# Reordered tail of the PEER output: final squares, norms, gate scaling, residual add and stores

A Trainium2 kernel in raw Bass, reviewed for correctness before it was run.

## The reference

~~~python
import math
import jax
import jax.numpy as jnp
from jax import lax
import numpy as np
D_MODEL = 1024
BATCH = 1
SEQ = 512
DEPTH = 1
ATTN_HEADS = 8
HEAD_DIM = 64
ATTN_WIDTH = ATTN_HEADS * HEAD_DIM
MOBA_BLOCK = 256
MOBA_TOPK = 3
MOBA_QCHUNK = 128
REL_BUCKETS = 32
REL_MAX_DISTANCE = 2048
GMLP_WIDTH = D_MODEL // 2
GMLP_GROUPS = 8
GMLP_GROUP_DIM = GMLP_WIDTH // GMLP_GROUPS
GMLP_CHUNK = 128
PEER_HEADS = 8
PEER_NKEYS = 128
PEER_EXPERTS = PEER_NKEYS * PEER_NKEYS
PEER_QDIM = 128
PEER_HALF = PEER_QDIM // 2
PEER_TOPK = 16
PEER_TOKCHUNK = 128
IN_WIDTH = 3 * ATTN_WIDTH + 2 * GMLP_WIDTH + 2 * D_MODEL
NORM_EPS = 1e-6
NEG_INF = -1e30
kernel_name = "hybrid_moba_gmlp_peer_block"
def rms_norm(x, g):
    xf = x.astype(jnp.float32)
    y = xf * lax.rsqrt(jnp.mean(xf * xf, axis=-1, keepdims=True) + NORM_EPS)
    return (y * g.astype(jnp.float32)).astype(x.dtype)
def layer_norm(x, g, b):
    xf = x.astype(jnp.float32)
    mu = jnp.mean(xf, axis=-1, keepdims=True)
    xc = xf - mu
    var = jnp.mean(xc * xc, axis=-1, keepdims=True)
    y = xc * lax.rsqrt(var + NORM_EPS) * g.astype(jnp.float32) + b.astype(jnp.float32)
    return y.astype(x.dtype)
def t5_bucket(rel):
    max_exact = REL_BUCKETS // 2
    n = jnp.maximum(rel, 0)
    nf = jnp.maximum(n, max_exact).astype(jnp.float32)
    large = max_exact + (jnp.log(nf / max_exact) / math.log(REL_MAX_DISTANCE / max_exact)
                         * (REL_BUCKETS - max_exact)).astype(jnp.int32)
    large = jnp.minimum(large, REL_BUCKETS - 1)
    return jnp.where(n < max_exact, n, large)
def moba_attention(q, k, v, rel_bias):
    B, S, H, dh = q.shape
    nb = -(-S // MOBA_BLOCK)
    pad = nb * MOBA_BLOCK - S
    q = q.transpose(0, 2, 1, 3)
    k = jnp.pad(k.transpose(0, 2, 1, 3), ((0, 0), (0, 0), (0, pad), (0, 0)))
    v = jnp.pad(v.transpose(0, 2, 1, 3), ((0, 0), (0, 0), (0, pad), (0, 0)))
    kb = k.reshape(B, H, nb, MOBA_BLOCK, dh)
    vb = v.reshape(B, H, nb, MOBA_BLOCK, dh)
    scale = dh ** -0.5
    q_blk = jnp.arange(S) // MOBA_BLOCK
    n_slots = min(MOBA_TOPK, nb - 1)
    if n_slots > 0:
        k_mean = jnp.mean(kb.astype(jnp.float32), axis=3)
        score = jnp.einsum('bhsd,bhnd->bhsn', q.astype(jnp.float32), k_mean)
        fully_past = jnp.arange(nb)[None, :] < q_blk[:, None]
        score = jnp.where(fully_past, score, NEG_INF)
        _, sel = lax.top_k(score, n_slots)
    else:
        sel = jnp.zeros((B, H, S, 0), jnp.int32)
    sel_valid = jnp.arange(n_slots)[None, :] < q_blk[:, None]
    nc = S // MOBA_QCHUNK
    q_c = q.reshape(B, H, nc, MOBA_QCHUNK, dh).transpose(2, 0, 1, 3, 4)
    sel_c = sel.reshape(B, H, nc, MOBA_QCHUNK, n_slots).transpose(2, 0, 1, 3, 4)
    valid_c = sel_valid.reshape(nc, MOBA_QCHUNK, n_slots)
    rb = rel_bias.T.astype(jnp.float32)
    b_ix = jnp.arange(B)[:, None, None]
    h_ix = jnp.arange(H)[None, :, None]
    offs = jnp.arange(MOBA_BLOCK)
    def one_chunk(args):
        qc, selc, validc, ci = args
        q_pos = ci * MOBA_QCHUNK + jnp.arange(MOBA_QCHUNK)
        own = (ci * MOBA_QCHUNK) // MOBA_BLOCK
        k_own = lax.dynamic_index_in_dim(kb, own, axis=2, keepdims=False)
        v_own = lax.dynamic_index_in_dim(vb, own, axis=2, keepdims=False)
        rel = q_pos[:, None] - (own * MOBA_BLOCK + offs)[None, :]
        lg = (jnp.einsum('bhqd,bhkd->bhqk', qc, k_own).astype(jnp.float32) * scale
              + rb[:, t5_bucket(rel)])
        logits = [jnp.where(rel >= 0, lg, NEG_INF)]
        for j in range(n_slots):
            idx = selc[..., j]
            k_j = kb[b_ix, h_ix, idx]
            rel_j = q_pos[:, None] - (idx[..., None] * MOBA_BLOCK + offs)
            lg = (jnp.einsum('bhqd,bhqkd->bhqk', qc, k_j).astype(jnp.float32) * scale
                  + rb[h_ix[..., None], t5_bucket(rel_j)])
            logits.append(jnp.where(validc[:, j][:, None], lg, NEG_INF))
        p = jax.nn.softmax(jnp.concatenate(logits, axis=-1), axis=-1).astype(vb.dtype)
        out = jnp.einsum('bhqk,bhkd->bhqd', p[..., :MOBA_BLOCK], v_own)
        for j in range(n_slots):
            v_j = vb[b_ix, h_ix, selc[..., j]]
            out = out + jnp.einsum('bhqk,bhqkd->bhqd',
                                   p[..., (j + 1) * MOBA_BLOCK:(j + 2) * MOBA_BLOCK], v_j)
        return out
    out = lax.map(one_chunk, (q_c, sel_c, valid_c, jnp.arange(nc)))
    return out.transpose(1, 0, 3, 2, 4).reshape(B, S, H * dh)
def spatial_gating(z_u, z_v, ln_g, ln_b, w_s, b_s):
    B, S, _ = z_u.shape
    u = jax.nn.gelu(z_u)
    v = layer_norm(jax.nn.gelu(z_v), ln_g, ln_b)
    nch = S // GMLP_CHUNK
    vc = v.reshape(B, nch, GMLP_CHUNK, GMLP_GROUPS, GMLP_GROUP_DIM)
    causal = jnp.tril(jnp.ones((GMLP_CHUNK, GMLP_CHUNK), dtype=bool))
    w = jnp.where(causal, w_s, jnp.zeros((), w_s.dtype)).astype(v.dtype)
    mixed = jnp.einsum('gts,bnsgc->bntgc', w, vc) + b_s.T[:, :, None].astype(v.dtype)
    return u * mixed.reshape(B, S, GMLP_WIDTH)
def token_mixing(h, w_in, gmlp_ln_g, gmlp_ln_b, gmlp_w_s, gmlp_b_s, rel_bias,
                 w_branch_attn, w_branch_gmlp, w_out):
    B, S, _ = h.shape
    proj = h @ w_in
    a3 = 3 * ATTN_WIDTH
    cuts = [ATTN_WIDTH, 2 * ATTN_WIDTH, a3, a3 + GMLP_WIDTH, a3 + 2 * GMLP_WIDTH,
            a3 + 2 * GMLP_WIDTH + D_MODEL]
    q, k, v, z_u, z_v, g_attn, g_gmlp = jnp.split(proj, cuts, axis=-1)
    heads = (B, S, ATTN_HEADS, HEAD_DIM)
    y_attn = moba_attention(q.reshape(heads), k.reshape(heads), v.reshape(heads), rel_bias)
    y_gmlp = spatial_gating(z_u, z_v, gmlp_ln_g, gmlp_ln_b, gmlp_w_s, gmlp_b_s)
    merged = (jax.nn.sigmoid(g_attn) * (y_attn @ w_branch_attn)
              + jax.nn.sigmoid(g_gmlp) * (y_gmlp @ w_branch_gmlp))
    return merged @ w_out
def peer_ffn(h, w_query, sub_keys, expert_u, expert_v):
    B, S, D = h.shape
    T = B * S
    x = h.reshape(T, D)
    q = (x @ w_query).reshape(T, PEER_HEADS, 2, PEER_HALF).astype(jnp.float32)
    sk = sub_keys.astype(jnp.float32)
    s1 = jnp.einsum('thd,kd->thk', q[:, :, 0], sk[0])
    s2 = jnp.einsum('thd,kd->thk', q[:, :, 1], sk[1])
    v1, i1 = lax.top_k(s1, PEER_TOPK)
    v2, i2 = lax.top_k(s2, PEER_TOPK)
    cand = (v1[..., :, None] + v2[..., None, :]).reshape(T, PEER_HEADS, PEER_TOPK * PEER_TOPK)
    sc, flat = lax.top_k(cand, PEER_TOPK)
    e = (jnp.take_along_axis(i1, flat // PEER_TOPK, axis=-1) * PEER_NKEYS
         + jnp.take_along_axis(i2, flat % PEER_TOPK, axis=-1))
    g = jax.nn.softmax(sc, axis=-1).astype(h.dtype)
    nchunk = T // PEER_TOKCHUNK
    def one_chunk(args):
        xc, ec, gc = args
        u = expert_u[ec]
        a = jax.nn.gelu(jnp.einsum('cd,chkd->chk', xc, u))
        return jnp.einsum('chk,chkd->cd', gc * a, expert_v[ec])
    out = lax.map(one_chunk, (x.reshape(nchunk, PEER_TOKCHUNK, D),
                              e.reshape(nchunk, PEER_TOKCHUNK, PEER_HEADS, PEER_TOPK),
                              g.reshape(nchunk, PEER_TOKCHUNK, PEER_HEADS, PEER_TOPK)))
    return out.reshape(B, S, D)
def setup_inputs(seed: int = 0) -> dict:
    key = jax.random.key(seed)
    ks = jax.random.split(key, 24)
    f32 = jnp.float32
    L = DEPTH
    def nrm(k, shape, scale):
        return jax.random.normal(k, shape, f32) * scale
    return {
        "x": nrm(ks[0], (BATCH, SEQ, D_MODEL), 1.0),
        "c": nrm(ks[1], (BATCH, D_MODEL), 1.0),
        "ada_w": nrm(ks[2], (L, D_MODEL, 6 * D_MODEL), 0.5 * D_MODEL ** -0.5),
        "ada_b": nrm(ks[3], (L, 6 * D_MODEL), 0.02),
        "pre_g1": 1.0 + nrm(ks[4], (L, D_MODEL), 0.02),
        "post_g1": 1.0 + nrm(ks[5], (L, D_MODEL), 0.02),
        "w_in": nrm(ks[6], (L, D_MODEL, IN_WIDTH), D_MODEL ** -0.5),
        "gmlp_ln_g": 1.0 + nrm(ks[7], (L, GMLP_WIDTH), 0.02),
        "gmlp_ln_b": nrm(ks[8], (L, GMLP_WIDTH), 0.02),
        "gmlp_w_s": nrm(ks[9], (L, GMLP_GROUPS, GMLP_CHUNK, GMLP_CHUNK), GMLP_CHUNK ** -0.5),
        "gmlp_b_s": 1.0 + nrm(ks[10], (L, GMLP_GROUPS, GMLP_CHUNK), 0.02),
        "rel_bias": nrm(ks[11], (REL_BUCKETS, ATTN_HEADS), 0.5),
        "w_branch_attn": nrm(ks[12], (L, ATTN_WIDTH, D_MODEL), ATTN_WIDTH ** -0.5),
        "w_branch_gmlp": nrm(ks[13], (L, GMLP_WIDTH, D_MODEL), GMLP_WIDTH ** -0.5),
        "w_out": nrm(ks[14], (L, D_MODEL, D_MODEL), D_MODEL ** -0.5),
        "pre_g2": 1.0 + nrm(ks[15], (L, D_MODEL), 0.02),
        "post_g2": 1.0 + nrm(ks[16], (L, D_MODEL), 0.02),
        "peer_w_query": nrm(ks[17], (L, D_MODEL, PEER_HEADS * PEER_QDIM), D_MODEL ** -0.5),
        "peer_sub_keys": nrm(ks[18], (L, 2, PEER_NKEYS, PEER_HALF), PEER_HALF ** -0.5),
        "peer_u": nrm(ks[19], (L, PEER_EXPERTS, D_MODEL), D_MODEL ** -0.5),
        "peer_v": nrm(ks[20], (L, PEER_EXPERTS, D_MODEL), D_MODEL ** -0.5),
    }
def reference(x, c, ada_w, ada_b, pre_g1, post_g1, w_in, gmlp_ln_g, gmlp_ln_b,
              gmlp_w_s, gmlp_b_s, rel_bias, w_branch_attn, w_branch_gmlp, w_out,
              pre_g2, post_g2, peer_w_query, peer_sub_keys, peer_u, peer_v):
    cond = jax.nn.silu(c)
    for l in range(DEPTH):
        mod = cond @ ada_w[l] + ada_b[l]
        sh1, sc1, gt1, sh2, sc2, gt2 = jnp.split(mod[:, None, :], 6, axis=-1)
        h = rms_norm(x, pre_g1[l]) * (1.0 + sc1) + sh1
        y = token_mixing(h, w_in[l], gmlp_ln_g[l], gmlp_ln_b[l], gmlp_w_s[l], gmlp_b_s[l],
                         rel_bias, w_branch_attn[l], w_branch_gmlp[l], w_out[l])
        x = x + gt1 * rms_norm(y, post_g1[l])
        h = rms_norm(x, pre_g2[l]) * (1.0 + sc2) + sh2
        y = peer_ffn(h, peer_w_query[l], peer_sub_keys[l], peer_u[l], peer_v[l])
        x = x + gt2 * rms_norm(y, post_g2[l])
    return x
_drawn_inputs = setup_inputs
def setup_inputs(seed=0):
    import zlib
    import numpy as np
    out = dict(_drawn_inputs(seed))
    spreads = {}
    factors = {'gmlp_ln_g': 3.466, 'gmlp_ln_b': 3.648, 'gmlp_b_s': 2.87, 'post_g2': 8.0}
    for name, (base, spread) in spreads.items():
        noise = np.random.default_rng([zlib.crc32(name.encode()), seed]).standard_normal(out[name].shape)
        drawn = base * np.exp(spread * noise) if base else spread * noise
        out[name] = jnp.asarray(drawn.astype(out[name].dtype))
    for name, factor in factors.items():
        out[name] = (out[name] * factor).astype(out[name].dtype)
    return out
~~~

## The kernel before

This version passed the check below.

Parts that the change does not touch are left out, as marked.

~~~python
from contextlib import ExitStack
import math
import numpy as np
import concourse.bass as bass
from concourse import mybir
P = 128
D = 1024
S = 512
NT = S // P
KD = D // P
HALF = 512
H, DH = 8, 64
AW = H * DH
GW = D // 2
G, GD = 8, 64
BUCKETS, MAX_DIST = 32, 2048
PH, NK, QD = 8, 128, 128
TOPK = 16
EPS = 1e-6
NEG = -1e30
LOWEST = -3.0e38
F32 = mybir.dt.float32
F32R = mybir.dt.float32r
U32 = mybir.dt.uint32
ALU = mybir.AluOpType
ACT = mybir.ActivationFunctionType
AX = mybir.AxisListType.X
N_ADA, N_IN = 6 * D // HALF, (3 * AW + 2 * GW + 2 * D) // HALF
ADA_COLS = 4
ADA_ORDER = [0, 2, 1, 3] + list(range(ADA_COLS, N_ADA))
IN_ORDER = [0, 1, 4, 2, 3] + list(range(5, N_IN))
BLOCKS = [("in", b) for b in IN_ORDER] + [(kind, b) for kind in ("branch", "out") for b in range(2)]
SLOT = {block: (n + 1) % 2 for n, block in enumerate(BLOCKS[:N_IN])}
SLOT |= {("branch", 0): 0, ("branch", 1): 1, ("out", 0): 2, ("out", 1): 0}
TURN = {block: sum(SLOT[other] == SLOT[block] for other in BLOCKS[:n]) for n, block in enumerate(BLOCKS)}
RING = 3
PAIRS = [(block, q) for two in (range(2), range(2, 4)) for block in BLOCKS[:2] for q in two] \
    + [(block, q) for block in BLOCKS[2:N_IN + 2] for q in range(4)]
PAIR_NO = {pair: p for p, pair in enumerate(PAIRS)}
THIRD_HI = 18
# ... lines 41 to 53 left out
GRP, XGRP = 4, 2
EXTRA = (1, 3)
PART = 3
ROWS = GRP + XGRP
DT = NT - 1
EX = P // 2
DS = DT * P - EX
STEP = 4
N_STEP = NK // STEP
RUN, AHEAD_AT = 16, 9
N_RUN = NK // RUN
BEGUN = 2
BEGUN_WITH = {61 + 2 * n: (n // 4, n % 4) for n in range(8)}
# ... lines 67 to 81 left out
PIECES = ((0, 3, TOPK), (3, 8, 4), (8, TOPK, 1))
FROM = [sum((i1 - i0) * nj for i0, i1, nj in PIECES[:n]) for n in range(4)]
CANDS = FROM[3]
PAST = FROM[1] // 4 - 3
EARLY = 24
PICKS_WITH = EARLY - 4
OWN, SPLIT = NT - 1, NT - 2
POOL_ROWS = (0, 2, 0, 1)
# ... lines 90 to 104 left out
LATE_COLS = [("col", 1), ("col", 3)]
# ... lines 106 to 114 left out
LOW, HIGH = (0, 1, 2, 3), (4, 5, 6, 7)
# ... lines 116 to 147 left out
BESIDE = [("sc", 2, q) for q in range(4)] + [("pq", 3, f) for f in range(2)] \
    + [("sc", 3, q) for q in range(4)] + [("kT", t) for t in range(1, DT)]
place(BESIDE, range(4))
AHEAD = [(k, part) for k in range(N_RUN) for part in range(4)]
AHEAD_WITH = {}
for _g in range(4, EARLY):
    AHEAD_WITH[_g] = [AHEAD.pop(0) for _ in range(min(len(AHEAD), 1 if _g < 10 else 2))]
AHEAD_OUT = {_g + 1: k for _g in AHEAD_WITH for k, part in AHEAD_WITH[_g] if part == 3}
WITH_GROUP = [("match", 2, 0)] + [("query", 3, n) for n in range(PH)] + [("match", 3, 0)]
NORMS = [(0, t) for t in range(NT)] + [(k, t) for t in range(NT) for k in (1, 2)]
NORM_NO = {norm: n + 1 for n, norm in enumerate(NORMS)}
def build(nc, x, c, ada_w, ada_b, rows_g, w_in, ln_gb, w_s, b_s, rel, w_branch, w_out, w_query, keys,
  u_exp, u_by_key, v_exp, hot, ident_in, anti_in, out):
    bias_dram = nc.dram_tensor("bias_scratch", [H, 2 * S], F32, kind="Internal").ap()
    ctx = ExitStack()
    with ctx:
        def sb(name, shape, dt=F32):
            return ctx.enter_context(nc.sbuf_tensor(name, shape, dt))
        def sem(name):
            return ctx.enter_context(nc.semaphore(name))
# ... lines 168 to 209 left out
        pqT = at("pqT", 24, [P, PH, P])
        acc0 = at("acc0", 28, [P, D])
        skb = at("skb", 32, [P, 2 * NK])
        junk2 = at("junk2", 87.5, [P, D])
        picks = [at(f"picks{t}", kb, [P, 3, P]) for t, kb in enumerate((99.5, 101, 177, 175.5))]
        h2T = at("h2T", 119.5, [P, KD, S])
        wq = at("wq", 135.5, [P, 2, KD, HALF])
        cands = at("cands", 167.5, [P, PH, CANDS])
        top = at("top", 171, [P, 2 * PH, TOPK])
        top_i = at("top_i", 172, [P, 2 * PH, TOPK], U32)
        best = at("best", 173, [P, PH, TOPK])
        shifted = at("shifted", 173.5, [P, 2, P])
        halves_span = [at(f"halves{n}", kb, [P, kbs * 256]) for n, (kb, kbs) in enumerate(((35.5, 8), (167.5, 24), (135.5, 8)))]
        def halves_of(t):
            span = halves_span[(0, 1, 1, 2)[t]]
# ... lines 225 to 227 left out
        starts = at("starts", 102.5, [P, P])
        expd = [at(f"expd{e}", kb, [P, P]) for e, kb in enumerate((91.5, 103, 108.5, 174.5))]
        h2 = [at(f"h2_{t}", kb, [P, D]) for t, kb in enumerate((183.5, 187.5, 183.5))] + [h2_own]
        scores = at("scores", 191.5, [P, 2, PH, 2 * NK])
        early, late = (at(f"lists{e}", kb, [P, 1280]) for e, kb in enumerate((92, 103.5)))
        def places_of(t):
            m = early if t == 0 else late
# ... lines 235 to 248 left out
        gate_by = at("gate_by", 175.5, [P, NK // GRP, ROWS])
        first_hot1 = [at(f"first_hot1_{r}", kb, [P, 4, P]) for r, kb in enumerate((109.5, 111.5))]
        first_hot2 = [at(f"first_hot2_{r}", kb, [P, 4, P]) for r, kb in enumerate((113.5, 115.5))]
        apart = at("apart", 117.5, [P, 4, P])
        late_apart = at("late_apart", 28, [P, 4, P])
        hot1 = [at(f"hot1_{r}", kb, [P, 4, P]) for r, kb in enumerate((163.5, 165.5, 167.5, 169.5))]
        hot2 = [at(f"hot2_{r}", kb, [P, 4, P]) for r, kb in enumerate((24, 26, 171.5, 32))]
        lane_i = at("lane_i", 174.5, [P, P], mybir.dt.int32)
        lane = at("lane", 175, [P, P])
# ... lines 258 to 262 left out
        u_lo = at("u_lo", 145.5, [P, 2, KD, P], F32R)
        v_hi = at("v_hi", 153.5, [P, 2, D], F32R)
        v_lo = at("v_lo", 161.5, [P, 2, D], F32R)
        gel = at("gel", 169.5, [P, 2, DS])
        gated = at("gated", 172.5, [P, 2, DS])
        g_both = at("g_both", 177, [P, 2, DS, 2], F32R)
        u_rows = [at(f"u_rows{s}", 99.5 + 4 * s, [P, D]) for s in range(ROWS)]
        v_rows = [at(f"v_rows{s}", kb, [P, D]) for s, kb in enumerate((0, 4, 8, 12, 123.5, 127.5))]
        x_back = at("x_back", 35.5, [P, NT, D])
        u_early = [at(f"u_early{s}", 4 * s, [P, KD, P]) for s in range(4)]
        a_out = [at(f"a_out{s}", 28 + 1.25 * s, [P, DS]) for s in range(3)]
        a_early = at("a_early", 32.5, [P, DS])
        h2T_kept = at("h2T_kept", 0, [P, KD, DS])
        gel_begun = [at(f"gel_begun{c}", 12 + 1.25 * c, [P, DS]) for c in range(BEGUN)]
        acc_x = at("acc_x", 24, [P, D])
        fold = at("fold", 32, [P, 2, EX])
        y_out = at("y_out", 99.5, [P, DT, D])
        y_parts = at("y_parts", 111.5, [P, D])
        junk3 = at("junk3", 115.5, [P, D])
        tiny = small[:, 224:256]
        idx_u, idx_v = tiny[:, 0:ROWS].bitcast(U32), tiny[:, ROWS:2 * ROWS].bitcast(U32)
        dots, dots_gelu, coef = (tiny[:, n * ROWS:(n + 1) * ROWS] for n in (2, 3, 4))
        y_sq, y_rstd = tiny[:, 0:7], tiny[:, 7:11]
        def y_bank(t, f):
            return (banks[2 * t + f] if t < DT - 1 else banks[6 + f])[:, :]
        def mod(row):
            return gate2[:, :] if row == 5 else mods3[:, row - 2, :]
        def cols(a, n=1):
            return small[:, a:a + n]
        sumsq, ms, rstd = (lambda k, t: cols(4 * k + t)), (lambda k, t: cols(16 + 4 * k + t)), \
            (lambda k, t: cols(32 + 4 * k + t))
        mhalf = cols(48)
        one = cols(49)
        four_picks = small[:, 216:224].rearrange("p (a j) -> p a j", a=2)
        bs = cols(52, G)
        bn, mv = (lambda t: cols(60 + 6 * t, 6)), (lambda t: cols(84 + 2 * t, 2))
        v_ms, v_rstd = (lambda t: cols(92 + t)), (lambda t: cols(96 + t))
        mx, nmx, rsum, rinv = (lambda h, i: cols(100 + 4 * (h % 4) + i)), (lambda h, i: cols(116 + 4 * (h % 4) + i)), \
            (lambda h, i: cols(132 + 4 * (h % 4) + i)), (lambda h, i: cols(148 + 4 * (h % 4) + i))
        ccol, ecol, scol = cols(164, KD), cols(172, KD), cols(180, KD)
        rel_sb = small[0:BUCKETS + 1, 188:188 + H]
        shift_col, scale_col = small[:, 216:224], small[:, 224:232]
# ... lines 305 to 308 left out
        banks = [ctx.enter_context(nc.psum_tensor(f"bank{i}", [P, HALF], F32)) for i in range(8)]
# ... lines 310 to 353 left out
        w_stored = [sem(f"w_stored{i}") for i in range(2)]
        w_upper_stored = sem("w_upper_stored")
        x_saved, x_returned = sem("x_saved"), sem("x_returned")
        u_raw_in, v_raw_in, w_row_in = ([sem(f"{n}{q}") for q in range(STEP)]
                                        for n in ("u_raw_in", "v_raw_in", "w_row_in"))
        u_hi_done, u_lo_done, v_hi_done, v_lo_done, a_full, gel_done, gated_done, g_hi_done, g_lo_done, v_done = (
            sem(n) for n in ("u_hi_done", "u_lo_done", "v_hi_done", "v_lo_done", "a_full", "gel_done",
                             "gated_done", "g_hi_done", "g_lo_done", "v_done"))
        y_full, y_squared, y_normed = sem("y_full"), sem("y_squared"), sem("y_normed")
        h2x_in, ex_ready, ex_in, ex_placed = (sem(n) for n in ("h2x_in", "ex_ready", "ex_in", "ex_placed"))
        fold_ready, parts_copied, folded = sem("fold_ready"), sem("parts_copied"), sem("folded")
        idx_u_set, idx_v_set, u_rows_in, v_rows_in, u_rows_used, v_rows_used = (
            [sem(f"{n}{part}") for part in range(ROWS // PART)]
            for n in ("idx_u_set", "idx_v_set", "u_rows_in", "v_rows_in", "u_rows_used", "v_rows_used"))
        coef_tick, acc_tick = sem("coef_tick"), sem("acc_tick")
        a_early_full, a_copied, a_saved, a_early_in = (
            sem(n) for n in ("a_early_full", "a_copied", "a_saved", "a_early_in"))
        chunks_summed, mods_ready = sem("chunks_summed"), sem("mods_ready")
        out_ready, out_stored = sem("out_ready"), sem("out_stored")
        dve_tick, pool_passed, scores_read = sem("dve_tick"), sem("pool_passed"), sem("scores_read")
        w_dram = nc.dram_tensor("w_scratch", [P, SPLIT, NK, P], F32, kind="Internal").ap()
        x_dram = nc.dram_tensor("x_scratch", [S, D], F32, kind="Internal").ap()
        DS_GROUPS = P // 4
        ALL_GROUPS = DS // 4
        v_rows_by = v_exp.rearrange("(i b) d -> b i d", b=NK)
        class Blocks:
            def __init__(self, array, axis):
                self.array, self.axis = array, axis
            def __getitem__(self, b):
                at_b = slice(b, b + 1) if isinstance(b, int) else bass.ds(b, 1)
                if self.axis == 0:
                    return self.array[at_b].rearrange("o p n -> (o p) n")
                if self.axis == 2:
                    return self.array[:, :, at_b].rearrange("p t o n -> p (t o) n")
                return self.array[:, at_b].rearrange("p o n -> p (o n)")
        a_dram = nc.dram_tensor("a_scratch", [N_RUN, P, DS], F32, kind="Internal").ap()
        u_blocks, v_blocks, w_rows, a_blocks = Blocks(u_by_key, 0), Blocks(v_rows_by, 0), Blocks(w_dram, 2), Blocks(a_dram, 0)
        def early_landed(k):
            return x_in[k % 4], 32 + 16 * (k // 4 + 1)
        def pair_done(eng, p):
# ... lines 394 to 396 left out
            else:
                eng.wait_ge(pairs_used, sum(not jobs_of(r)[2] for r in range(p + 1)))
        def landed(eng, block, halves=(0, 1)):
            for half in halves:
# ... lines 401 to 406 left out
        def ada_landed(eng, b, half):
            r, turn_of = ada_place(ADA_ORDER.index(b))
            eng.wait_ge(ada_in[r][half], 16 * (turn_of + 1))
            return ada_rows(ADA_ORDER.index(b))
        sources = {"ada": ada_w, "in": w_in, "branch": w_branch, "out": w_out}
        def w_src(kind, b):
            return sources[kind][:, b * HALF:(b + 1) * HALF].rearrange("(k p) n -> p k n", p=P)
        block = ctx.enter_context(nc.Block())
        @block.sync
        def _(sp):
# ... lines 417 to 423 left out
            def load(block, half):
# ... lines 425 to 427 left out
                elif block[0] == "out":
                    pair_done(sp, 4 * N_IN - 1)
                rows = slice(4 * half, 4 * half + 4)
                sp.dma_start(ring[:, SLOT[block], rows], w_src(*block)[:, rows]).then_inc(blk_in[SLOT[block]][half], 16)
            def load_ada(b):
                n = ADA_ORDER.index(b)
                r, turn_of = ada_place(n)
                if turn_of:
                    sp.wait_ge(chunks_summed, max(m for m in range(n) if ada_place(m)[0] == r) + 1)
                for half in range(2):
                    rows = slice(4 * half, 4 * half + 4)
                    sp.dma_start(ada_rows(n)[:, rows], w_src("ada", b)[:, rows]).then_inc(ada_in[r][half], 16)
            for t in range(NT):
# ... lines 441 to 450 left out
            sp.dma_start(mods3[:, :, :].rearrange("p a d -> p (a d)"),
                         ada_b[2 * D:5 * D].partition_broadcast(P)).then_inc(ada_b2_in, 16)
            sp.dma_start(gate2, ada_b[5 * D:6 * D].partition_broadcast(P)).then_inc(ada_b2_in, 16)
            load_ada(5)
            sp.dma_start(bs, b_s).then_inc(bs_in, 16)
# ... lines 456 to 511 left out
            for half in range(2):
                rows, cut = slice(half * EX, (half + 1) * EX), slice(half * EX, (half + 1) * EX)
                sp.dma_start(ex_picks[rows, 0], starts[EX:P, cut]).then_inc(ex_in, 16)
                sp.dma_start(ex_picks[rows, 1], picks[SPLIT][EX:P, 2, cut]).then_inc(ex_in, 16)
# ... lines 516 to 528 left out
                b, q = n * RUN + c, c % STEP
                sp.wait_ge(v_lo_done, b + 1)
                sp.wait_ge(gated_done, b + 1)
                if is_ahead(c + STEP):
                    sp.dma_start(a_early, a_blocks[n + (c + STEP) // RUN]).then_inc(a_early_in, 16)
                else:
                    load_units(q, b + STEP)
                load_values(q, b + STEP)
                load_gates(q, b + STEP)
            sp.wait_ge(a_saved, 16 * N_RUN)
            with sp.Fori(0, N_RUN - 1) as n:
                for place in range(RUN):
                    refill(n, place)
            for place in range(RUN - STEP):
                refill(N_RUN - 1, place)
            sp.wait_ge(u_lo_done, split(N_RUN, 0))
            for t in range(NT):
                sp.dma_start(x_back[:, t, :], x_dram[t * P:(t + 1) * P, :]).then_inc(x_returned, 16)
            sp.wait_ge(out_ready, 1)
            sp.dma_start(out[0, OWN * P:(OWN + 1) * P, :], acc0).then_inc(out_stored, 16)
            for t in range(DT):
                for f in range(2):
                    half = slice(f * HALF, (f + 1) * HALF)
                    sp.wait_ge(out_ready, 2 * t + f + 2)
                    sp.dma_start(out[0, t * P:(t + 1) * P, half], y_out[:, t, half]).then_inc(out_stored, 16)
            sp.wait_ge(out_stored, 16 * (2 * DT + 1))
        @block.gpsimd
        def _(pool):
            chain = [0]
            def link(ins):
                chain[0] += 1
                ins.then_inc(pool_chain, 1)
                pool.wait_ge(pool_chain, chain[0])
            def norm(k, t):
                pool.wait_ge(sq_ready, NORM_NO[k, t])
                link(pool.tensor_scalar(ms(k, t), sumsq(k, t), 1.0 / D, EPS, ALU.mult, ALU.add))
                pool.tensor_tensor(rstd(k, t), ms(k, t), mhalf, ALU.pow).then_inc(rstd_ready, 1)
            pool.memset(rel_sb, NEG).then_inc(rel_mask, 1)
            link(pool.memset(mhalf, -0.5))
            for t in range(NT):
                norm(0, t)
            stored(pool, ("ext", 0), ("ext", 1))
# ... lines 571 to 580 left out
            for t in range(NT):
                pool.wait_ge(v_var, t + 1)
                link(pool.tensor_scalar(v_ms(t), mv(t)[:, 1:2], 1.0, EPS, ALU.mult, ALU.add))
                pool.tensor_tensor(v_rstd(t), v_ms(t), mhalf, ALU.pow).then_inc(v_rs, 1)
            multiplied(pool, *group("ba"))
            pool.dma_start(skb, keys).then_inc(keys_in, 16)
            for k, t in NORMS[NT:2 * NT]:
                norm(k, t)
            pool.memset(one, 1.0).then_inc(pool_const, 1)
            link(pool.iota(lane_i, pattern=[[1, P]], base=0, channel_multiplier=0))
            pool.tensor_copy(lane, lane_i).then_inc(pool_const, 1)
            for k, t in NORMS[2 * NT:3 * NT]:
                norm(k, t)
            def gather(n, part, table, rows, ix, ix_set, landed):
                slots = slice(part * PART, (part + 1) * PART)
                at_n = slice(n, n + 1) if isinstance(n, int) else bass.ds(n, 1)
                pool.tensor_copy(ix[:, slots], idx_by[:, at_n, slots].rearrange("p o s -> p (o s)")).then_inc(ix_set[part], 1)
                pool.wait_ge(ix_set[part], n + 1)
# ... lines 599 to 644 left out
                gather_u(0, part)
            pool.wait_ge(x_saved, 16 * NT)
            pool.wait_ge(a_early_full, N_RUN)
            pool.wait_ge(a_full, BEGUN)
            gather_v(0, 0)
            pool.wait_ge(gated_done, BEGUN)
            gather_v(0, 1)
            def next_rows(n):
                for part in range(2):
                    pool.wait_ge(u_rows_used[part], n + 1)
                    pool.nop().then_inc(pool_passed, 1)
                    gather_u(n + 1, part)
                for part in range(2):
                    pool.wait_ge(v_rows_used[part], n + 1)
                    pool.nop().then_inc(pool_passed, 1)
                    gather_v(n + 1, part)
            with pool.Fori(0, N_STEP - 1) as n:
                next_rows(n)
            pool.wait_ge(y_squared, 1)
            link(pool.tensor_scalar(y_sq[:, 2 * DT:2 * DT + 1], y_sq[:, 2 * DT:2 * DT + 1], 1.0, D * EPS,
                                    ALU.mult, ALU.add))
            pool.tensor_tensor(y_rstd[:, DT:DT + 1], y_sq[:, 2 * DT:2 * DT + 1], mhalf, ALU.pow).then_inc(y_normed, 1)
            for t in range(DT):
                pool.wait_ge(y_squared, 2 * t + 3)
                a, b = (y_sq[:, 2 * t + f:2 * t + f + 1] for f in range(2))
                link(pool.tensor_scalar(a, a, b, D * EPS, ALU.add, ALU.add))
                pool.tensor_tensor(y_rstd[:, t:t + 1], a, mhalf, ALU.pow).then_inc(y_normed, 1)
        @block.tensor
        def _(pe):
            def start(*job):
                if PLACES[job][1]:
                    pe.wait_ge(free(*job), PLACES[job][1])
                return bank(*job)
            def full(last, *job):
                last.then_inc(bank_full[PLACES[job][0]], 1)
            def product(job, pairs):
                o = start(*job)
                for k, (a, b) in enumerate(pairs):
                    last = pe.matmul(o[:, :], a, b, start=(k == 0), stop=(k == len(pairs) - 1))
                full(last, *job)
            def transposes(job, blocks):
                o = start(*job)
                for k, a in enumerate(blocks):
                    last = pe.transpose(o[:, k * P:(k + 1) * P], a, ident[:, :])
                full(last, *job)
            pe.wait_ge(hot_in, 16)
            pe.wait_ge(rel_in, 16)
            for f in range(2):
                o = start("ext", f)
                full(pe.matmul(o[0:H, :], rel_sb, hot_sb[:, f * HALF:(f + 1) * HALF], start=True, stop=True),
                     "ext", f)
            pe.wait_ge(ident_landed, 16)
# ... lines 697 to 703 left out
            def columns(b):
                n = ADA_ORDER.index(b)
                pe.wait_ge(cond_ready, 1)
                pe.wait_ge(chunks_summed, n + 1)
# ... lines 708 to 711 left out
            def pair(p, some=range(4)):
# ... lines 713 to 722 left out
                else:
                    pe.wait_ge(yg_lo_done, q - 1)
                    rows = [(yg_hi[:, 2 * (q - 2) + c], yg_lo[:, 2 * (q - 2) + c]) for c in range(2)]
                for j, job in enumerate(jobs):
                    if j not in some:
                        continue
                    o = start(*job) if first else bank(*job)
                    cut = slice(j * P, (j + 1) * P)
                    for c in range(2):
                        high, low = rows[c]
                        if block[0] == "in" and block[1] < 2:
                            terms = [(hi[:, c, cut], high), (hi[:, c, cut], low), (lo[:, c, cut], high)]
                        else:
                            terms = [(high[:, cut], hi[:, c]), (high[:, cut], lo[:, c]), (low[:, cut], hi[:, c])]
                        for n, (a, b) in enumerate(terms):
                            last = pe.matmul(o[:, :], a, b, start=(first and c == 0 and n == 0),
                                             stop=(last_pair and c == 1 and n == 2))
# ... lines 740 to 971 left out
            def second(n, c):
# ... lines 973 to 981 left out
                if is_last:
                    last.then_inc(y_full, 1)
                for t in range(DT - 1):
                    hi, lo = (g_both[:, r, t * P:(t + 1) * P, a] for a in range(2))
# ... lines 986 to 990 left out
                    if is_last:
                        last.then_inc(y_full, 1)
                if not is_last:
                    last.then_inc(v_done, 1)
# ... lines 995 to 1010 left out
            pe.wait_ge(gel_done, NK)
            pe.wait_ge(v_rows_used[1], N_STEP)
            for f in range(2):
                half = slice(f * HALF, (f + 1) * HALF)
                pe.matmul(banks[6 + f][EX:P, :], fold[:, 1], acc_x[:, half], start=True, stop=True)
                pe.wait_ge(parts_copied, f + 1)
                pe.matmul(banks[6 + f][0:EX, :], fold[:, 0], y_parts[:, half], start=True, stop=True).then_inc(folded, 1)
        @block.scalar
        def _(act):
# ... lines 1020 to 1023 left out
            def squares(k, t, a, spare):
                if NT * k + t:
                    act.wait_ge(sq_ready, NT * k + t)
                act.activation(spare, a, ACT.Square, accum_out=sumsq(k, t)).then_inc(sq_ready, 1)
            act.wait_ge(c_in, 16)
            act.activation(ecol, ccol, ACT.Exp, scale=-1.0).then_inc(cond_exp, 1)
# ... lines 1030 to 1032 left out
            for f in range(2):
                o = take(act, "ext", f)
                act.activation(ext[:, f * HALF:(f + 1) * HALF], o[0:H, :], ACT.Copy).then_inc(free("ext", f), 1)
            for t in range(NT):
                act.wait_ge(rstd_ready, t + 1)
# ... lines 1038 to 1147 left out
            def mixer_half(t, f):
                o = take(act, "y", t, f)
                act.activation(nat[:, t, f * HALF:(f + 1) * HALF], o[:, :], ACT.Copy).then_inc(free("y", t, f), 1)
            def mixer_out(t):
                mixer_half(t, 0)
# ... lines 1153 to 1155 left out
            def squares_of(k, t, a, spare):
                act.wait_ge(sq_ready, sq[0])
                act.activation(spare, a, ACT.Square, accum_out=sumsq(k, t)).then_inc(sq_ready, 1)
                sq[0] += 1
            def gates_exp(t):
# ... lines 1161 to 1321 left out
            def half_gates(n, c):
                j, q = n * RUN + c, c % STEP
                at_j = slice(j, j + 1) if isinstance(j, int) else bass.ds(j, 1)
                act.activation(w_row[:, q, DS - EX:DS], staged[SPLIT][:, at_j].rearrange("p o t -> p (o t)"), ACT.Copy)
            def block_step(n, c):
# ... lines 1327 to 1345 left out
            def own_gelu(n):
                act.wait_ge(u_rows_used[1], n + 1)
                act.activation(dots_gelu, dots, ACT.Gelu_apprx_tanh).then_inc(own_gelu_done, 1)
            v_high(0, 0)
            act.wait_ge(w_staged, ALL_GROUPS)
            half_gates(0, 0)
            for c in range(1, BEGUN):
                gelu_begun(c)
            def run(n):
                for c in range(RUN):
                    block_step(n, c)
                    first_rows = isinstance(n, int) and n == 0 and c < STEP
                    if c % STEP == (2 if first_rows else 1):
                        own_gelu(n * (RUN // STEP) + c // STEP)
            run(0)
            with act.Fori(1, N_RUN - 1) as n:
                run(n)
            run(N_RUN - 1)
            act.wait_ge(v_rows_used[1], N_STEP)
            act.wait_ge(sq_ready, sq[0])
            act.activation(junk3, acc0, ACT.Square, accum_out=y_sq[:, 2 * DT:2 * DT + 1]).then_inc(y_squared, 1)
            act.wait_ge(y_full, 1)
            for f in range(2):
                act.activation(y_parts[:, f * HALF:(f + 1) * HALF], banks[2 * (DT - 1) + f][:, :], ACT.Copy)\
                    .then_inc(parts_copied, 1)
            for t in range(DT):
                if t < DT - 1:
                    act.wait_ge(y_full, t + 2)
                for f in range(2):
                    if t == DT - 1:
                        act.wait_ge(folded, f + 1)
                    act.wait_ge(y_squared, 2 * t + f + 1)
                    act.activation(junk3[:, 0:HALF], y_bank(t, f), ACT.Square,
                                   accum_out=y_sq[:, 2 * t + f:2 * t + f + 1]).then_inc(y_squared, 1)
        @block.vector
        def _(dve):
            chain = [0]
            def link(ins):
                chain[0] += 1
                ins.then_inc(dve_chain, 1)
                dve.wait_ge(dve_chain, chain[0])
            dve.wait_ge(cond_exp, 1)
            link(dve.tensor_scalar(scol, ecol, 1.0, None, ALU.add))
            link(dve.reciprocal(scol, scol))
            link(dve.tensor_tensor(scol, scol, ccol, ALU.mult))
            dve.memset(ones, 1.0).then_inc(cond_ready, 1)
            o = take(dve, "colT")
            dve.tensor_copy(ada_b_col[:, 0:KD], o[:, 0:KD])
            dve.tensor_scalar(ada_b_col[:, KD:2 * KD], o[:, KD:2 * KD], 1.0, None, ALU.add)
            dve.tensor_copy(gain1_col, o[:, 2 * KD:3 * KD]).then_inc(free("colT"), 1)
            stored(dve, ("colT",))
            def plus_bias(b):
                o = take(dve, "ada", b)
                half = mod(b // 2)[:, (b % 2) * HALF:(b % 2 + 1) * HALF]
                dve.tensor_tensor(half, o[:, :], half, ALU.add).then_inc(free("ada", b), 1)
            def with_gain(row):
# ... lines 1402 to 1405 left out
            def chunks(b):
                n = ADA_ORDER.index(b)
                s = sums[:, n % 2]
                if n >= 2:
# ... lines 1410 to 1413 left out
                for k in range(1, KD):
                    link(ins)
                    if k == 4:
                        ada_landed(dve, b, 1)
                    ins = dve.scalar_tensor_tensor(s, w[:, k, :], scol[:, k:k + 1], s, ALU.mult, ALU.add)
                ins.then_inc(chunks_summed, 1)
            def column(b):
                o = take(dve, "col", b)
                at_b = slice(4 * (b % 2), 4 * (b % 2) + 4)
                if b < 2:
                    link(dve.tensor_tensor(shift_col[:, at_b], o[:, 0:4], ada_b_col[:, 0:KD][:, at_b], ALU.add))
                else:
                    link(dve.tensor_tensor(scale_col[:, at_b], o[:, 0:4], ada_b_col[:, KD:2 * KD][:, at_b], ALU.add))
                    link(dve.tensor_tensor(scale_col[:, at_b], scale_col[:, at_b], gain1_col[:, at_b], ALU.mult))
                dve.nop().then_inc(free("col", b), 1)
            def rows_scaled(q):
# ... lines 1430 to 1433 left out
            def rows_low(q):
                dve.wait_ge(h_hi_done, q + 1)
                dve.wait_ge(h_scaled, q + 1)
                two = slice(2 * q, 2 * q + 2)
                dve.tensor_tensor(hT_lo[:, two], xnT[:, two], hT_hi[:, two].bitcast(F32), ALU.subtract)\
                    .then_inc(h_lo_done, 1)
            def low(p):
                block, q = PAIRS[p]
                two = slice(2 * q, 2 * q + 2)
                dve.wait_ge(w_hi_done, p + 1)
                dve.tensor_tensor(ring_lo[:, SLOT[block], two], ring[:, SLOT[block], two],
                                  w_hi[hi_slot(p)].bitcast(F32), ALU.subtract).then_inc(w_lo_done, 1)
            def zv_spread(t):
                stored(dve, ("in", 4, t))
                link(dve.bn_stats(bn(t), zv[:, t, :]))
                dve.bn_aggr(mv(t), bn(t)).then_inc(v_var, 1)
            def zv_normed(t):
                dve.wait_ge(v_rs, t + 1)
                link(dve.tensor_scalar(zv[:, t, :], zv[:, t, :], mv(t)[:, 0:1], v_rstd(t), ALU.subtract, ALU.mult))
                link(dve.tensor_tensor(zv[:, t, :], zv[:, t, :], ln_row[:, 0, :], ALU.mult))
                dve.tensor_tensor(zv[:, t, :], zv[:, t, :], ln_row[:, 1, :], ALU.add).then_inc(v_normed, 1)
# ... lines 1455 to 1796 left out
            def own(n, q):
# ... lines 1798 to 1800 left out
                if q < 2:
                    dve.wait_ge(u_rows_in[part], n * rows_in + rows_in)
                    for s in slots:
                        ins = dve.scalar_tensor_tensor(u_rows[s], u_rows[s], 1.0, h2x if s in EXTRA else h2_own,
                                                       ALU.mult, ALU.mult, accum_out=dots[:, s:s + 1])
                    ins.then_inc(u_rows_used[part], 1)
                    return
                after_first = not isinstance(n, int) or n > 0
                if q == 2:
                    dve.wait_ge(own_gelu_done, n + 1)
                    if after_first:
                        dve.wait_ge(v_rows_used[1], n)
                    at_n = slice(n, n + 1) if isinstance(n, int) else bass.ds(n, 1)
                    dve.tensor_tensor(coef, dots_gelu, gate_by[:, at_n].rearrange("p o s -> p (o s)"), ALU.mult)\
                        .then_inc(coef_tick, 1)
                    dve.wait_ge(coef_tick, n + 1)
                dve.wait_ge(v_rows_in[part], n * rows_in + rows_in)
                for s in slots:
                    into = acc_x if s in EXTRA else acc0
                    if s == 1 and after_first:
                        dve.wait_ge(acc_tick, n * 4 - 1)
# ... lines 1822 to 1827 left out
                    elif s == 4:
                        dve.wait_ge(v_rows_used[0], n + 1)
                    elif s == 5:
                        dve.wait_ge(acc_tick, n * 4 + 4)
                    ins = dve.scalar_tensor_tensor(into, v_rows[s], coef[:, s:s + 1], into, ALU.mult, ALU.add)
                    ins.then_inc(v_rows_used[part] if s % PART == PART - 1 else acc_tick, 1)
            v_low(0, 0)
            dve.wait_ge(h2x_in, 32)
# ... lines 1836 to 1845 left out
            block_step(0, 1)
            own(0, 0)
            next_values(0, 1)
            block_step(0, 2)
            own(0, 1)
            next_values(0, 2)
            block_step(0, 3)
            own(0, 2)
            own(0, 3)
            next_values(0, 3)
            two = ident.rearrange("p (t a) -> p t a", a=2)
            dve.tensor_tensor(fold[:, 0], two[:, :, 0], two[:, :, 1], ALU.add)
            dve.tensor_tensor(fold[:, 1], ident[:, 0:EX], ident[:, EX:P], ALU.add).then_inc(fold_ready, 1)
            blocks(0, range(STEP, RUN))
            with dve.Fori(1, N_RUN - 1) as n:
                blocks(n, range(RUN))
            blocks(N_RUN - 1, range(RUN))
            dve.wait_ge(v_rows_used[1], N_STEP)
            dve.wait_ge(y_normed, 1)
            dve.wait_ge(x_returned, 16 * NT)
            r = y_rstd[:, DT:DT + 1]
            link(dve.scalar_tensor_tensor(acc0, acc0, r, gate2, ALU.mult, ALU.mult))
            dve.tensor_tensor(acc0, x_back[:, OWN, :], acc0, ALU.add).then_inc(out_ready, 1)
            for t in range(DT):
                r = y_rstd[:, t:t + 1]
                dve.wait_ge(y_normed, t + 2)
                for f in range(2):
                    half = slice(f * HALF, (f + 1) * HALF)
                    link(dve.scalar_tensor_tensor(y_out[:, t, half], y_bank(t, f), r, gate2[:, half],
                                                  ALU.mult, ALU.mult))
                    dve.tensor_tensor(y_out[:, t, half], x_back[:, t, half], y_out[:, t, half], ALU.add)\
                        .then_inc(out_ready, 1)
def kernel(x, c, ada_w, ada_b, pre_g1, post_g1, w_in, gmlp_ln_g, gmlp_ln_b, gmlp_w_s, gmlp_b_s, rel_bias,
           w_branch_attn, w_branch_gmlp, w_out, pre_g2, post_g2, peer_w_query, peer_sub_keys, peer_u, peer_v):
    import concourse.bacc as bacc
    from concourse.bass_utils import run_bass_kernel_spmd
    a = np.asarray
    half = QD // 2
    keys = np.zeros((QD, 2 * NK), np.float32)
    for side in range(2):
        keys[side * half:(side + 1) * half, side * NK:(side + 1) * NK] = a(peer_sub_keys)[0, side].T
    arrays = {
        "x": a(x), "c": a(c)[0].reshape(KD, P).T, "ada_w": a(ada_w)[0], "ada_b": a(ada_b)[0],
        "rows_g": np.concatenate([a(pre_g1)[0], a(post_g1)[0], a(pre_g2)[0], a(post_g2)[0]]),
        "w_in": a(w_in)[0], "ln_gb": np.stack([a(gmlp_ln_g)[0], a(gmlp_ln_b)[0]]),
        "w_s": a(gmlp_w_s)[0].transpose(2, 0, 1), "b_s": a(gmlp_b_s)[0].T, "rel": a(rel_bias),
        "w_branch": np.concatenate([a(w_branch_attn)[0], a(w_branch_gmlp)[0]]), "w_out": a(w_out)[0],
        "w_query": a(peer_w_query)[0], "keys": keys, "u_exp": a(peer_u)[0],
        "u_by_key": a(peer_u)[0].reshape(NK, NK, KD, P).transpose(1, 3, 2, 0).reshape(NK, P, KD * NK),
        "v_exp": a(peer_v)[0],
# ... lines 1896 to 1900 left out
    args = [nc.dram_tensor(k, list(v.shape), F32, kind="ExternalInput").ap() for k, v in arrays.items()]
    out = nc.dram_tensor("out", [1, S, D], F32, kind="ExternalOutput").ap()
# ... lines 1903 to 1905 left out
~~~

## The change

The end of the kernel is rearranged so that less work waits on the last reciprocal root. ScalarE squares token tile 0 before waiting for the gathered-row tile, and each square gets its own scratch region so that the squares need no waits on one another. VectorE multiplies every tile by `gate2` while the norms are still being computed, so only one fused multiply-add per piece remains once the norm arrives. Pool, SP and VectorE all follow one order, `ENDS`, with semaphore thresholds derived from `squared(t)`.

~~~diff
--- before.py
+++ after.py
@@ -277,13 +277,18 @@
         acc_x = at("acc_x", 24, [P, D])
         fold = at("fold", 32, [P, 2, EX])
         y_out = at("y_out", 99.5, [P, DT, D])
         y_parts = at("y_parts", 111.5, [P, D])
-        junk3 = at("junk3", 115.5, [P, D])
+        y_own = at("y_own", 119.5, [P, D])
+        own_junk = at("own_junk", 67.5, [P, D])
+        y_junk = at("y_junk", 71.5, [P, DT, D])
         tiny = small[:, 224:256]
         idx_u, idx_v = tiny[:, 0:ROWS].bitcast(U32), tiny[:, ROWS:2 * ROWS].bitcast(U32)
         dots, dots_gelu, coef = (tiny[:, n * ROWS:(n + 1) * ROWS] for n in (2, 3, 4))
         y_sq, y_rstd = tiny[:, 0:7], tiny[:, 7:11]
+        ENDS = [0, OWN, 1, 2]
+        def squared(t):
+            return sum(1 if e == OWN else 2 for e in ENDS[:ENDS.index(t) + 1])
         def y_bank(t, f):
             return (banks[2 * t + f] if t < DT - 1 else banks[6 + f])[:, :]
         def mod(row):
             return gate2[:, :] if row == 5 else mods3[:, row - 2, :]
@@ -368,9 +373,9 @@
         coef_tick, acc_tick = sem("coef_tick"), sem("acc_tick")
         a_early_full, a_copied, a_saved, a_early_in = (
             sem(n) for n in ("a_early_full", "a_copied", "a_saved", "a_early_in"))
         chunks_summed, mods_ready = sem("chunks_summed"), sem("mods_ready")
-        out_ready, out_stored = sem("out_ready"), sem("out_stored")
+        out_ready, out_stored, y_scaled = sem("out_ready"), sem("out_stored"), sem("y_scaled")
         dve_tick, pool_passed, scores_read = sem("dve_tick"), sem("pool_passed"), sem("scores_read")
         w_dram = nc.dram_tensor("w_scratch", [P, SPLIT, NK, P], F32, kind="Internal").ap()
         x_dram = nc.dram_tensor("x_scratch", [S, D], F32, kind="Internal").ap()
         DS_GROUPS = P // 4
@@ -543,14 +548,16 @@
                 refill(N_RUN - 1, place)
             sp.wait_ge(u_lo_done, split(N_RUN, 0))
             for t in range(NT):
                 sp.dma_start(x_back[:, t, :], x_dram[t * P:(t + 1) * P, :]).then_inc(x_returned, 16)
-            sp.wait_ge(out_ready, 1)
-            sp.dma_start(out[0, OWN * P:(OWN + 1) * P, :], acc0).then_inc(out_stored, 16)
-            for t in range(DT):
+            for t in ENDS:
+                if t == OWN:
+                    sp.wait_ge(out_ready, squared(OWN))
+                    sp.dma_start(out[0, OWN * P:(OWN + 1) * P, :], y_own).then_inc(out_stored, 16)
+                    continue
                 for f in range(2):
                     half = slice(f * HALF, (f + 1) * HALF)
-                    sp.wait_ge(out_ready, 2 * t + f + 2)
+                    sp.wait_ge(out_ready, squared(t) + f - 1)
                     sp.dma_start(out[0, t * P:(t + 1) * P, half], y_out[:, t, half]).then_inc(out_stored, 16)
             sp.wait_ge(out_stored, 16 * (2 * DT + 1))
         @block.gpsimd
         def _(pool):
@@ -659,16 +666,16 @@
                     pool.nop().then_inc(pool_passed, 1)
                     gather_v(n + 1, part)
             with pool.Fori(0, N_STEP - 1) as n:
                 next_rows(n)
-            pool.wait_ge(y_squared, 1)
-            link(pool.tensor_scalar(y_sq[:, 2 * DT:2 * DT + 1], y_sq[:, 2 * DT:2 * DT + 1], 1.0, D * EPS,
-                                    ALU.mult, ALU.add))
-            pool.tensor_tensor(y_rstd[:, DT:DT + 1], y_sq[:, 2 * DT:2 * DT + 1], mhalf, ALU.pow).then_inc(y_normed, 1)
-            for t in range(DT):
-                pool.wait_ge(y_squared, 2 * t + 3)
-                a, b = (y_sq[:, 2 * t + f:2 * t + f + 1] for f in range(2))
-                link(pool.tensor_scalar(a, a, b, D * EPS, ALU.add, ALU.add))
+            for t in ENDS:
+                pool.wait_ge(y_squared, squared(t))
+                if t == OWN:
+                    a = y_sq[:, 2 * DT:2 * DT + 1]
+                    link(pool.tensor_scalar(a, a, 1.0, D * EPS, ALU.mult, ALU.add))
+                else:
+                    a, b = (y_sq[:, 2 * t + f:2 * t + f + 1] for f in range(2))
+                    link(pool.tensor_scalar(a, a, b, D * EPS, ALU.add, ALU.add))
                 pool.tensor_tensor(y_rstd[:, t:t + 1], a, mhalf, ALU.pow).then_inc(y_normed, 1)
         @block.tensor
         def _(pe):
             def start(*job):
@@ -1360,24 +1367,29 @@
             run(0)
             with act.Fori(1, N_RUN - 1) as n:
                 run(n)
             run(N_RUN - 1)
-            act.wait_ge(v_rows_used[1], N_STEP)
             act.wait_ge(sq_ready, sq[0])
-            act.activation(junk3, acc0, ACT.Square, accum_out=y_sq[:, 2 * DT:2 * DT + 1]).then_inc(y_squared, 1)
+            def squares_at_end(t):
+                if t == OWN:
+                    act.wait_ge(v_rows_used[1], N_STEP)
+                    act.activation(own_junk, acc0, ACT.Square, accum_out=y_sq[:, 2 * DT:2 * DT + 1]).then_inc(y_squared, 1)
+                    return
+                for f in range(2):
+                    if t == DT - 1:
+                        act.wait_ge(folded, f + 1)
+                    act.activation(y_junk[:, t, f * HALF:(f + 1) * HALF], y_bank(t, f), ACT.Square,
+                                   accum_out=y_sq[:, 2 * t + f:2 * t + f + 1]).then_inc(y_squared, 1)
             act.wait_ge(y_full, 1)
             for f in range(2):
                 act.activation(y_parts[:, f * HALF:(f + 1) * HALF], banks[2 * (DT - 1) + f][:, :], ACT.Copy)\
                     .then_inc(parts_copied, 1)
-            for t in range(DT):
-                if t < DT - 1:
-                    act.wait_ge(y_full, t + 2)
-                for f in range(2):
-                    if t == DT - 1:
-                        act.wait_ge(folded, f + 1)
-                    act.wait_ge(y_squared, 2 * t + f + 1)
-                    act.activation(junk3[:, 0:HALF], y_bank(t, f), ACT.Square,
-                                   accum_out=y_sq[:, 2 * t + f:2 * t + f + 1]).then_inc(y_squared, 1)
+            act.wait_ge(y_full, 2)
+            squares_at_end(0)
+            squares_at_end(OWN)
+            act.wait_ge(y_full, 3)
+            squares_at_end(1)
+            squares_at_end(2)
         @block.vector
         def _(dve):
             chain = [0]
             def link(ins):
@@ -1860,22 +1872,26 @@
             with dve.Fori(1, N_RUN - 1) as n:
                 blocks(n, range(RUN))
             blocks(N_RUN - 1, range(RUN))
             dve.wait_ge(v_rows_used[1], N_STEP)
-            dve.wait_ge(y_normed, 1)
+            dve.tensor_tensor(y_own, acc0, gate2, ALU.mult).then_inc(y_scaled, 1)
+            for t in range(DT):
+                for f in range(2):
+                    dve.wait_ge(y_squared, squared(t) + f - 1)
+                    half = slice(f * HALF, (f + 1) * HALF)
+                    dve.tensor_tensor(y_out[:, t, half], y_bank(t, f), gate2[:, half], ALU.mult).then_inc(y_scaled, 1)
             dve.wait_ge(x_returned, 16 * NT)
-            r = y_rstd[:, DT:DT + 1]
-            link(dve.scalar_tensor_tensor(acc0, acc0, r, gate2, ALU.mult, ALU.mult))
-            dve.tensor_tensor(acc0, x_back[:, OWN, :], acc0, ALU.add).then_inc(out_ready, 1)
-            for t in range(DT):
+            dve.wait_ge(y_scaled, 2 * DT + 1)
+            for n, t in enumerate(ENDS):
+                dve.wait_ge(y_normed, n + 1)
                 r = y_rstd[:, t:t + 1]
-                dve.wait_ge(y_normed, t + 2)
+                if t == OWN:
+                    dve.scalar_tensor_tensor(y_own, y_own, r, x_back[:, OWN, :], ALU.mult, ALU.add).then_inc(out_ready, 1)
+                    continue
                 for f in range(2):
                     half = slice(f * HALF, (f + 1) * HALF)
-                    link(dve.scalar_tensor_tensor(y_out[:, t, half], y_bank(t, f), r, gate2[:, half],
-                                                  ALU.mult, ALU.mult))
-                    dve.tensor_tensor(y_out[:, t, half], x_back[:, t, half], y_out[:, t, half], ALU.add)\
-                        .then_inc(out_ready, 1)
+                    dve.scalar_tensor_tensor(y_out[:, t, half], y_out[:, t, half], r, x_back[:, t, half],
+                                             ALU.mult, ALU.add).then_inc(out_ready, 1)
 def kernel(x, c, ada_w, ada_b, pre_g1, post_g1, w_in, gmlp_ln_g, gmlp_ln_b, gmlp_w_s, gmlp_b_s, rel_bias,
            w_branch_attn, w_branch_gmlp, w_out, pre_g2, post_g2, peer_w_query, peer_sub_keys, peer_u, peer_v):
     import concourse.bacc as bacc
     from concourse.bass_utils import run_bass_kernel_spmd
~~~

## The check

The check is the build for the chip, then a run in the instruction-level simulator with its race detector on. The run must end, and the outputs must be finite and agree with the reference within bounds. The ways it can end:

A. it passes
B. a data race: two accesses to the same memory (SBUF, PSUM or DRAM) that nothing orders, a PSUM bank conflict among them
C. a semaphore race: a wait that different increments can meet, or an increment or clear that is not ordered with a wait and can change what the wait sees
D. deadlock or hang: instructions wait on each other for ever, whether the build finds the cycle, the simulator stops, or the run times out
E. NaN or inf turns up in an output or on the way
F. wrong values: finite, but they differ from the reference by more than the check allows
G. a read of memory that was never written or still holds another tile's data, or an access out of bounds
H. the build refuses the kernel: no space, an operand or instruction that the hardware rules do not allow, or a check of the builder such as low-precision accumulation
I. the chip stops the program with an error

## The review, before the run

**Counts.** `ENDS = [0, OWN, 1, 2]` with OWN = 3 makes `squared` return 2, 3, 5 and 7.
- ScalarE raises `y_squared` in that order: tile 0 gives 1 and 2, OWN gives 3, tile 1 gives 4 and 5, tile 2 gives 6 and 7.
- Pool waits for 2, 3, 5, 7 and raises `y_normed` to 1..4. VectorE waits `n + 1` over the same list.
- `out_ready` rises 1, 2 | 3 | 4, 5 | 6, 7, and SP waits for `squared(t) + f - 1` or `squared(OWN)`, the same values.
- `y_scaled` gets 1 + 6 = 7 increments against `2 * DT + 1` = 7. `out_stored` still ends at 16·7.
- Each of these semaphores except `out_stored` is raised by one engine's compute instructions, in order, and `out_stored`, raised by DMAs, is waited for only at its total, so no wait can be met by a different increment.

**PSUM.** VectorE reads bank (t, f) only after `y_squared` reaches `squared(t) + f - 1`, which is that bank's own square. ScalarE has then moved to another bank. Tile 0 waits for `y_full` 2, tile 1 for 3, and tile 2 for `folded`, the same meanings as before. While ScalarE copies banks 4 and 5, TensorE writes banks 0 to 3, as it could before.

**Same-engine hazards on VectorE.** `y_own` reads `acc0` after `v_rows_used[1]` reaches N_STEP; that increment is on slot 5's write into `acc0`. The in-place `scalar_tensor_tensor` follows `dve.wait_ge(y_scaled, 2 * DT + 1)`, so the scaled values have landed. `x_back` is covered by `x_returned`.

**Least trusted place: the columns of `tiny`.** `y_sq` is columns 0–6 and `y_rstd` 7–10. `idx_u` is 0–5 and `idx_v` 6–11. ScalarE used to wait for `v_rows_used[1]` before any of this; now tile 0 goes first.
- Squares of tile 0 write columns 0 and 1, which are `idx_u`. The last `own_gelu(31)` on ScalarE waited for `u_rows_used[1]` ≥ 32, so both u gathers have landed.
- Pool's `y_rstd[:, 0]` is column 7, which is `idx_v` slot 1, read by `gather_v(31, 0)`. `own(31, 2)` waits on `v_rows_in[0]`. The visible pattern of `own` and `next_values` puts it ahead of VectorE's work for block 127. TensorE needs that work before `y_full`, and ScalarE needs `y_full` before `y_squared`, so the gather is ordered.
- The other gather, `gather_v(31, 1)`, reads columns 9–11, which tile 0 does not touch.
- Columns 6, 8, 9 and 10 are written only after ScalarE's `v_rows_used[1]` wait, directly or through `y_squared` ≥ 3.

**Reused SBUF.**
- `y_own` at 119.5 KB is exactly `u_rows[5]`, finished in `own(31, 1)`.
- `y_out` covers `u_rows[0..2]` and `y_parts` covers `u_rows[3]`. The earlier `y_parts` write is covered by `own_gelu(31)`.
- `own_junk` and `y_junk` fill 67.5–83.5 KB, and the owner of that region is in omitted lines. The size suggests a third 16 KB ring slot, later expert staging. Any operand of block 127 is dead once `y_full` ≥ 1, because TensorE consumed it or its product. The remaining risk is a long-lived tensor there, such as `gate2` or `idx_by`.
- Every square writes a distinct junk range, so dropping the `y_squared` self-waits leaves no overwrite on ScalarE.

**Deadlock.** ScalarE's OWN wait needs `own(31, 3)`, which needs `own_gelu(31)`, already issued. TensorE's fold needs `parts_copied`, issued before that wait. VectorE waits for `y_squared` 7 only after its row work is done, and Pool has issued all gathers. There is no cycle.

**Numerics and legality.** (y·gate2)·r + x equals the old product apart from rounding. Each VectorE operation has at most one PSUM input, which the Trainium skill's "PSUM — Partial Sum Buffer" requires. All inputs start at partition 0. One added semaphore is the only new resource.

A 88%, B 6%, C 1%, D 1%, E 1%, F 1%, G 1%, H 1%, I 0%.

Forecast: A.

## The result

The version passed the check. It also gave the right result on a Trainium2 chip.

## An earlier try

An earlier version of this change failed with a data race:

~~~text
PsumBankConflict: PSUM bank conflict (core 0): DVE READ(bank0) and the earlier Activation READ(bank0) both use PSUM bank 0, partitions 0-31, and nothing orders them: the earlier instruction is Activation instruction #1194 and engine DVE is only synchronized with Activation instructions through #1191. Two engines may not access one 2048-byte PSUM bank within the same 32-partition quadrant at the same time, reads included and whether or not their bytes overlap (here partitions 0-127 on Activation and 0-127 on DVE): the bank is one single-ported RAM per partition and the hardware does not arbitrate. On trn2 the NEFF runs to completion and NRT reports TRAINIUM_NC_ERROR_TYPE_PSUM_COLLISION (NRT_EXEC_COMPLETED_WITH_ERR, code 1004), a colliding read can return corrupted data and a colliding Activation or DVE write is mostly dropped; measured for every pairing of a PE write, an Activation read or write and a DVE read or write in one block, clean across quadrants and across banks. Order the two with a semaphore wait, or put them on different banks. (neuron-cc's scheduler fences such pairs, in a pass concourse does not run; Tile serializes the accesses to each PSUM bank.)
[cut]
~~~

From that version to this one:

~~~diff
--- before.py
+++ after.py
@@ -1870,22 +1870,19 @@
             dve.tensor_tensor(fold[:, 1], ident[:, 0:EX], ident[:, EX:P], ALU.add).then_inc(fold_ready, 1)
             blocks(0, range(STEP, RUN))
             with dve.Fori(1, N_RUN - 1) as n:
                 blocks(n, range(RUN))
             blocks(N_RUN - 1, range(RUN))
             dve.wait_ge(v_rows_used[1], N_STEP)
             dve.tensor_tensor(y_own, acc0, gate2, ALU.mult).then_inc(y_scaled, 1)
             for t in range(DT):
                 for f in range(2):
-                    if t < DT - 1:
-                        dve.wait_ge(y_full, t + 2)
-                    else:
-                        dve.wait_ge(folded, f + 1)
+                    dve.wait_ge(y_squared, squared(t) + f - 1)
                     half = slice(f * HALF, (f + 1) * HALF)
                     dve.tensor_tensor(y_out[:, t, half], y_bank(t, f), gate2[:, half], ALU.mult).then_inc(y_scaled, 1)
             dve.wait_ge(x_returned, 16 * NT)
             dve.wait_ge(y_scaled, 2 * DT + 1)
             for n, t in enumerate(ENDS):
                 dve.wait_ge(y_normed, n + 1)
                 r = y_rstd[:, t:t + 1]
                 if t == OWN:
                     dve.scalar_tensor_tensor(y_own, y_own, r, x_back[:, OWN, :], ALU.mult, ALU.add).then_inc(out_ready, 1)
~~~

## Why

The shown failure decides the riskiest place, which is the PSUM banks. In the earlier try VectorE scaled tile 0 after `dve.wait_ge(y_full, t + 2)`. ScalarE squares the same bank after `act.wait_ge(y_full, 2)`. Both were released by TensorE and nothing ordered them against each other. The tool named it: "DVE READ(bank0) and the earlier Activation READ(bank0) both use PSUM bank 0, partitions 0-31". Two reads are enough for a conflict, as the Trainium skill's "PSUM — Partial Sum Buffer" also says.

The version before the change could not meet this. In its tail VectorE read a bank only after `y_normed`, which Pool raised after both squares of that tile. Moving the gate2 product ahead of the norm removed that order. The passing version restores it with `dve.wait_ge(y_squared, squared(t) + f - 1)`.

The numbers fit bank by bank. ScalarE's increments come in the order tile 0 (1, 2), OWN (3), tile 1 (4, 5), tile 2 (6, 7). VectorE waits for 1, 2, then 4, 5, then 6, 7, each the count of the square on that very bank. ScalarE does not read a bank again after its square. The same wait carries TensorE's writes, since the square itself followed `y_full` or `folded`. One less in the formula would let VectorE into a bank whose square may still run, which is the conflict above (not run).

The count depends on `ENDS`, not on the tile number. Tile 1 begins at 4 because OWN took 3. A leftover `2 * t + f + 1` would wait for 3 at tile 1 and be one too early (not run).

`acc0` can now be read by two engines at once, ScalarE for its square and VectorE for `dve.tensor_tensor(y_own, acc0, gate2, ALU.mult)`. This is safe because the product goes to `y_own`. Scaling `acc0` in place, as the old tail did after the norm, could now write it under the square (not run).

The last operation reads what VectorE itself wrote earlier. `dve.wait_ge(y_scaled, 2 * DT + 1)` waits for all seven products. The skill's "VectorE: DVE Perf Modes" says the flush between operations does not make such a read safe.

Dropping the `y_squared` self-waits on ScalarE rests on the separate junk regions. The old code sent every square to `junk3`; now `own_junk` and the slices of `y_junk` are disjoint.

There is no cycle. In code order ScalarE issues the copies that raise `parts_copied` before the OWN wait, so TensorE's fold can end. VectorE waits for the tile 2 squares only after its row work.

Two things are supported by the pass rather than by shown lines. The former use of 67.5 to 83.5 KB is left out. The chain that ends `gather_v(31, 0)` before column 7 of `tiny` is rewritten runs partly through left-out lines. No time is shown, so whether the tail became shorter is not settled.

## On a chip

This version also gave the right result on a Trainium2 chip, so a chip run of it is not left open; how many runs were made, and with how much slack between engines, is not shown. The tool message says that on trn2 a bank conflict lets the program run to completion, reports code 1004 and can return corrupted data, so the order must come from the semaphores and not from timing.

## The review in hindsight

The forecast was right. The deciding step was "VectorE reads bank (t, f) only after `y_squared` reaches `squared(t) + f - 1`, which is that bank's own square." That is the single wait by which the passing version differs from the earlier try that failed.

One step was too broad: "Any operand of block 127 is dead once `y_full` ≥ 1, because TensorE consumed it or its product." In `second`, the first `y_full` increment of the last block comes before `for t in range(DT - 1)`, whose matmuls still read `g_both`. Those operands therefore live on past `y_full` 1. It does no harm here, because `g_both` at 177 KB and `v_hi` and `v_lo` at 153.5 and 161.5 KB lie outside the junk regions. The argument should have rested on those addresses.

The review rightly kept a residual chance for the region at 67.5 KB, whose earlier owner is in left-out lines.

## What to carry to other kernels

When work is moved ahead of a wait, list every order that wait gave by the way. Here the wait for the norm had also kept VectorE off a PSUM bank that ScalarE was still reading, and waiting for the producer alone brought a read-against-read conflict. When two engines consume one bank, let the second wait for the first consumer's increment on that bank, and recount the threshold in the order in which the increments are really made.
